# A change to a kernel

A Trainium2 kernel in raw Bass. Each change is traced through the code before it is run; then its result is given, and at the end why.

## The inputs

From the reference program:

~~~python
D_MODEL = 1024
BATCH = 1
SEQ = 256
DEPTH = 1
EPS = 1e-6
ROPE_THETA = 500000.0
Q_BLOCK = 128
MLA_HEADS = 8
MLA_Q_LORA = 256
MLA_KV_LORA = 128
MLA_NOPE = 64
MLA_ROPE = 32
MLA_V = 64
DSA_HEADS = 8
DSA_HEAD_DIM = 64
DSA_ROT = DSA_HEAD_DIM // 4
IDX_HEADS = 8
IDX_DIM = 64
IDX_ROT = IDX_DIM // 4
TOPK_MAX = 256
N_EXPERTS = 32
TOP_K = 4
D_FF = 1024
SWIGLU_LIMIT = 7.0
SWIGLU_ALPHA = 1.702
EXPERT_BLOCK = 256
IN_SPLITS = (MLA_Q_LORA, MLA_KV_LORA, MLA_ROPE,
             DSA_HEADS * DSA_HEAD_DIM, DSA_HEAD_DIM, DSA_HEAD_DIM,
             IDX_HEADS * IDX_DIM, IDX_DIM, IDX_HEADS,
             D_MODEL, D_MODEL)
D_IN = 256 + 128 + 32 + 512 + 64 + 64 + 512 + 64 + 8 + D_MODEL + D_MODEL
kernel_name = 'hybrid_mla_dsa_gated_moe_block'
_drawn_inputs = setup_inputs
def setup_inputs(seed: int = 0) -> dict:
    key = jax.random.key(seed)
    ks = jax.random.split(key, 20)
    f32 = jnp.float32
    L = DEPTH
    def nrm(k, shape, scale):
        return jax.random.normal(k, shape, f32) * scale
    def gain(k, shape):
        return 1.0 + 0.1 * jax.random.normal(k, shape, f32)
    return {
        'x': nrm(ks[0], (BATCH, SEQ, D_MODEL), 1.0),
        'positions': jnp.tile(jnp.arange(SEQ, dtype=jnp.int32)[None, :], (BATCH, 1)),
        'attn_norm_g': gain(ks[1], (L, D_MODEL)),
        'w_in': nrm(ks[2], (L, D_MODEL, D_IN), D_MODEL ** -0.5),
        'mla_q_norm_g': gain(ks[3], (L, MLA_Q_LORA)),
        'mla_w_uq': nrm(ks[4], (L, MLA_Q_LORA, MLA_HEADS * (MLA_NOPE + MLA_ROPE)), MLA_Q_LORA ** -0.5),
        'mla_kv_norm_g': gain(ks[5], (L, MLA_KV_LORA)),
        'mla_w_ukv': nrm(ks[6], (L, MLA_KV_LORA, MLA_HEADS * (MLA_NOPE + MLA_V)), MLA_KV_LORA ** -0.5),
        'w_branch_mla': nrm(ks[7], (L, MLA_HEADS * MLA_V, D_MODEL), (MLA_HEADS * MLA_V) ** -0.5),
        'w_branch_dsa': nrm(ks[8], (L, DSA_HEADS * DSA_HEAD_DIM, D_MODEL), (DSA_HEADS * DSA_HEAD_DIM) ** -0.5),
        'w_out': nrm(ks[9], (L, D_MODEL, D_MODEL), D_MODEL ** -0.5),
        'ffn_norm_g': gain(ks[10], (L, D_MODEL)),
        'router_w': nrm(ks[11], (L, D_MODEL, N_EXPERTS), D_MODEL ** -0.5),
        'router_b': nrm(ks[12], (L, N_EXPERTS), 0.01),
        'w_gate_up': nrm(ks[13], (L, N_EXPERTS, D_MODEL, 2 * D_FF), D_MODEL ** -0.5),
        'b_gate_up': nrm(ks[14], (L, N_EXPERTS, 2 * D_FF), 0.02),
        'w_down': nrm(ks[15], (L, N_EXPERTS, D_FF, D_MODEL), D_FF ** -0.5),
        'b_down': nrm(ks[16], (L, N_EXPERTS, D_MODEL), 0.02),
        'final_norm_g': gain(ks[17], (D_MODEL,)),
    }
def setup_inputs(seed=0):
    import zlib
    import numpy as np
    out = dict(_drawn_inputs(seed))
    spreads = {}
    factors = {'b_gate_up': 5.161, 'b_down': 5.973}
    for name, (base, spread) in spreads.items():
        noise = np.random.default_rng([zlib.crc32(name.encode()), seed]).standard_normal(out[name].shape)
        drawn = base * np.exp(spread * noise) if base else spread * noise
        out[name] = __import__('jax').numpy.asarray(drawn.astype(out[name].dtype))
    for name, factor in factors.items():
        out[name] = (out[name] * factor).astype(out[name].dtype)
    return out
~~~

## The kernel

This version passes the check below. Parts that the changes do not touch are left out, as marked.

~~~python
from contextlib import ExitStack
import numpy as np
import concourse.bass as bass
from concourse import mybir
ALU = mybir.AluOpType
ACT = mybir.ActivationFunctionType
AXX = mybir.AxisListType.X
F32 = mybir.dt.float32
F32R = mybir.dt.float32r
I32 = mybir.dt.int32
P = 128
TOKENS, D = 256, 1024
TT = TOKENS // P
EPS = 1e-6
THETA = 500000.0
NEG = -1.0e30
REMOVED = -3.0e38
HEADS = 8
Q_LORA, KV_LORA, NOPE, ROPE, V_DIM = 256, 128, 64, 32, 64
QK = NOPE + ROPE
HD, ROT = 64, 16
TOPK = min(256, TOKENS // 4)
GATES_AT = Q_LORA + KV_LORA + ROPE + 2 * HEADS * HD + 3 * HD + HEADS
D_IN = GATES_AT + 2 * D
C_QB = Q_LORA + KV_LORA + ROPE
C_KB = C_QB + HEADS * HD
C_QI = C_KB + 2 * HD
C_KI = C_QI + HEADS * HD
EXPERTS, EXP_K, FF = 32, 4, 1024
LIMIT, ALPHA = 7.0, 1.702
SLOTS = 64
CHUNKS = TOKENS // SLOTS
TABLE = EXPERTS * (CHUNKS + 1)
KC = D // P
BLK = 512
UNIT = KC * BLK
RING = 6
FRONT_UNITS = 13
GU_UNITS, DN_UNITS = 4, 2
UNITS = GU_UNITS + DN_UNITS
SLOTS_W = 2 * UNITS
ORDER = (6, 7, 1, 8, 2, 3, 4, 9, 10, 5, 0, 11)
Z_UNITS = [[(C_KB, 128), (C_KI, HD + HEADS)], [(C_QI, 512)], [(C_QB, 512)], [(0, C_QB)]]
BATCHES = [(0, (0, 2, 4, 6)), (0, (1, 3, 5, 7)),
           (1, (0, 2)), (1, (1, 3)), (1, (4, 6)), (1, (5, 7))]
WARM = (4, 10, 6, 4)
GATES_IDX = (3,)
GATES_ATT = (0, 1, 2, 3, 4, 5, 6, 7, 8, 9, 10)
CONST = {"ident": P, "ones": P, "slot": P, "before": P, "causal": P, "invfreq": ROPE // 2}
CONST_AT = {}
for _name, _n in CONST.items():
    CONST_AT[_name] = sum(CONST[k] for k in CONST_AT)
KEPT = CONST_AT["before"]
def constants():
    r = np.arange(P)
    part = {
        "ident": np.eye(P),
        "before": (r[:, None] < r[None, :]),
        "ones": np.ones((P, P)),
        "slot": np.broadcast_to(r[None, :] % SLOTS, (P, P)),
        "causal": np.where(r[None, :] <= r[:, None], 0.0, NEG),
        "invfreq": np.broadcast_to(
            (np.float32(THETA) ** (-np.arange(ROPE // 2, dtype=np.float32) / np.float32(ROPE // 2))), (P, ROPE // 2)),
    }
    return np.concatenate([part[k].astype(np.float32) for k in CONST], axis=1)
def build(nc, x, positions, attn_norm_g, w_in, mla_q_norm_g, mla_w_uq, mla_kv_norm_g, mla_w_ukv,
# ... lines 67 to 70 left out
    with ctx:
        def sb(name, shape, dt=F32, scope=ctx):
            return scope.enter_context(nc.sbuf_tensor(name, shape, dt))
        def sem(name):
            return ctx.enter_context(nc.semaphore(name))
        cst = sb("cst", [P, KEPT])
        xs = sb("x_res", [P, TT, D])
        bias_gu = sb("bias_gu", [P, EXPERTS, 16])
        stat = sb("stat", [P, 16])
# ... lines 80 to 83 left out
        def fb(name, shape, dt=F32):
            return sb(name, shape, dt, front)
# ... lines 86 to 121 left out
        bd = fb("bd", [EXPERTS, D])
        sq = fb("sq", [P, D])
        z_kv = sq[:, 0:TT * 200].rearrange("p (t n) -> p t n", t=TT)
        gateT = fb("gateT", [EXPERTS, BLK])
# ... lines 126 to 146 left out
        raw = sb("raw", [P, SLOTS_W, UNIT])
# ... lines 148 to 156 left out
        final_g = raw[:, ORDER[0], 0:D]
        B = [ctx.enter_context(nc.psum_tensor(f"bank{i}", [P, BLK], F32)) for i in range(8)]
        ZB, TB, SB, VB = B[0:2], B[2:4], B[4:6], B[6:8]
        TURN = TB + SB
        ACC, GU, PREP, DN = B[0:4], B[4:6], B[6], B[7]
        def const(name, rows=P):
            a = CONST_AT[name]
            if a < KEPT:
                return cst[0:rows, a:a + CONST[name]]
            return cst2[0:rows, a - KEPT:a - KEPT + CONST[name]]
# ... lines 167 to 172 left out
        SMALL = 16 * 6
# ... lines 174 to 251 left out
        gath_ev = sem("gath_ev")
        xT_ps = sem("xT_ps")
        xT_ok = sem("xT_ok")
        sc_ps = sem("sc_ps")
        sc_ok = sem("sc_ok")
        used = sem("used")
        glu_ps = sem("glu_ps")
        glu_ev = sem("glu_ev")
        lin_ev = sem("lin_ev")
        turn_ps = sem("turn_ps")
        bias_ok = sem("bias_ok")
        glu_ok = sem("glu_ok")
        lin_ok = sem("lin_ok")
        sig2_ok = sem("sig2_ok")
        prod_ok = sem("prod_ok")
        act_ok = sem("act_ok")
        dn_ev = sem("dn_ev")
        scat_ps = sem("scat_ps")
        y_ok = sem("y_ok")
        y_sq = sem("y_sq")
        y_ms = sem("y_ms")
        y_rt = sem("y_rt")
        o_ok = sem("o_ok")
        fin_r = sem("fin_r")
        w_in_v = w_in[0].rearrange("(p c) n -> p c n", c=KC)
        w_uq_v = mla_w_uq[0].rearrange("(p c) n -> p c n", c=2)
        w_ukv_v = mla_w_ukv[0]
        w_br_v = [w[0].rearrange("(c p) n -> p c n", p=P) for w in (w_branch_mla, w_branch_dsa)]
        w_out_v = w_out[0].rearrange("(c p) n -> p c n", p=P)
        w_gu_v = w_gate_up[0].rearrange("e (b p c) n -> e b p (c n)", b=2, c=4)
        w_dn_v = w_down[0].rearrange("e (b p c) n -> e b p (c n)", b=2, c=4)
        def unit(n):
            return front_raw[:, n % RING, :]
        def unit3(n, cols=BLK):
            return unit(n)[:, 0:KC * cols].rearrange("p (c n) -> p c n", c=KC)
        U_UP, U_G, U_BR, U_WO = 4, 5, 9, 11
        up_q = unit(U_UP)[:, 0:2 * HEADS * QK].rearrange("p (c n) -> p c n", c=2)
        up_kv = unit(U_UP)[:, 2 * HEADS * QK:2 * HEADS * QK + HEADS * (NOPE + V_DIM)]
        br_w = [unit(U_BR + i)[:, 0:4 * D].rearrange("p (c n) -> p c n", c=4) for i in range(2)]
        EXTRA = [16 if s in (0, U_UP % RING) else 0 for s in range(RING)]
        def landed_front(eng, n):
            eng.wait_ge(raw_in[n % RING], 16 * (n // RING + 1) + EXTRA[n % RING])
        def used_up(eng, n):
            if n < U_UP:
                eng.wait_ge(z_ps, 2 * n + 2)
            elif n == U_UP:
                eng.wait_ge(up_ps, 4)
            elif n < U_BR:
                eng.wait_ge(g_ps, 4 * (n - U_G + 1))
            elif n < U_WO:
                eng.wait_ge(br_ps, KC)
            else:
                eng.wait_ge(wo_ps, 3 + n - U_WO)
        FRONT_LOADS = [len([n for n in range(FRONT_UNITS) if n % RING == s]) for s in range(SLOTS_W)]
        def arrived(slot):
            return 16 * FRONT_LOADS[slot] + (EXTRA[slot] if slot < RING else 0)
        def landed_expert(eng, j, place):
            slot = ORDER[place % SLOTS_W]
            eng.wait_ge(raw_in[slot], 16 * j + (16 * (place // SLOTS_W + 1) + arrived(slot)))
            return raw[:, slot, :]
        def units_through_gate_up(i):
            if isinstance(i, int) and i == 0:
                return GU_UNITS
            return UNITS * i + (GU_UNITS - DN_UNITS)
        def units_through_down(i):
            return UNITS * i + (UNITS + GU_UNITS)
        mT = hT
        def stepper(eng, signal):
            n = [0]
            def step(ins):
                n[0] += 1
                ins.then_inc(signal, 1)
                eng.wait_ge(signal, n[0])
            return step
        block = ctx.enter_context(nc.Block())
        @block.sync
        def _(sp):
            sp.dma_start(cst[:, :], consts[:, 0:KEPT]).then_inc(cst_in, 16)
            for t in range(TT):
                sp.dma_start(xs[:, t, :], x[0, t * P:(t + 1) * P, :]).then_inc(x_in[t], 16)
            sp.dma_start(g_in[:, :], attn_norm_g[0].rearrange("(p c) -> p c", c=KC)).then_inc(early_in, 16)
            for t in range(TT):
# ... lines 334 to 336 left out
            def load_front(n):
# ... lines 338 to 343 left out
                elif n == 0:
                    at = 0
                    for c0, w in Z_UNITS[0]:
                        sp.dma_start(unit3(0, 200)[:, :, at:at + w], w_in_v[:, :, c0:c0 + w]).then_inc(done, 16)
                        at += w
                elif n == U_UP:
# ... lines 350 to 359 left out
            def load_gate_up(e, u, slot):
                sp.dma_start(raw[:, slot, :], w_gu_v[e, u // 2, :, u % 2 * UNIT:(u % 2 + 1) * UNIT]).then_inc(raw_in[slot], 16)
            def load_down(e, u, slot):
                sp.dma_start(raw[:, slot, :], w_dn_v[e, u]).then_inc(raw_in[slot], 16)
            load_front(0)
            load_front(1)
# ... lines 366 to 373 left out
            sp.dma_start(g_tok[:, :, :], ffn_norm_g[0].rearrange("(h p c) -> p h c", h=2, c=4)).then_inc(bd_in, 16)
            sp.dma_start(bd[:, :], b_down[0]).then_inc(bd_in, 16)
            for n in range(4, FRONT_UNITS):
                load_front(n)
# ... lines 378 to 400 left out
            load_gate_up(2, 1, ORDER[11])
            def load_round(j, last):
                even = sp.snap((2 * j) % EXPERTS)
                odd = sp.snap((2 * j + 1) % EXPERTS)
                even_last = sp.snap((2 * j + (EXPERTS - 1)) % EXPERTS)
                even_next = sp.snap((2 * j + 2) % EXPERTS)
                def load(k, start, e, u):
                    sp.wait_ge(used, SLOTS_W * j + (k + 1 - SLOTS_W))
                    start(e, u, ORDER[k])
                load(0, load_gate_up, even, 2)
# ... lines 411 to 426 left out
            load_round(pairs - 1, True)
            sp.wait_ge(used, SLOTS_W * pairs + (1 - SLOTS_W))
            for n in range(2):
                sp.dma_start(final_g[:, n * BLK:(n + 1) * BLK],
                             final_norm_g[n * BLK:(n + 1) * BLK].partition_broadcast(P)).then_inc(final_in, 16)
            for t in range(TT):
                for n in range(2):
                    at = slice(n * BLK, (n + 1) * BLK)
                    sp.wait_ge(o_ok, 2 * t + n + 1)
                    sp.dma_start(out[0, t * P:(t + 1) * P, at], xs[:, t, at]).then_inc(out_done, 16)
            sp.wait_ge(out_done, 16 * 2 * TT)
        @block.tensor
        def _(pe):
            def gemm(o, lhs, rhs, n, start=True):
                for c in range(n):
                    mm = pe.matmul(o, lhs(c), rhs(c), start=start and c == 0, stop=c == n - 1)
                return mm
            def turned(o, src):
                return pe.transpose(o, src, ident)
# ... lines 446 to 454 left out
            for t in range(TT):
                mm = pe.matmul(B[6][:, t * P:(t + 1) * P], const("ones"), diag[:, t, :], start=True, stop=True)
            mm.then_inc(rstd_ps, 1)
            z_n = 0
            def z_unit(n):
# ... lines 460 to 462 left out
                for t in range(TT):
                    if z_n >= 2:
                        pe.wait_ge(z_ok, z_n - 1)
                    for c in range(KC):
                        if z_n == 0:
                            pe.wait_ge(hT_ok, c + 1)
                        mm = pe.matmul(ZB[t][:, 0:w], hT[:, c, t * P:(t + 1) * P], unit3(n, w)[:, c, :],
                                       start=c == 0, stop=c == KC - 1)
                    mm.then_inc(z_ps, 1)
                    z_n += 1
            def scores(b, q, k, signal):
                t, heads = BATCHES[b % 6]
                w = P * (t + 1)
                for m, h in enumerate(heads):
                    mm = pe.matmul(SB[b % 2][:, m * w:(m + 1) * w], q(h, t), k(h, w), start=True, stop=True)
                mm.then_inc(signal, 1)
            def pair_q(h, t):
                return qT[HD * (h % 2):HD * (h % 2) + HD, h // 2, t * P:(t + 1) * P]
            def pair_k(h, w):
                return kT[HD * (h % 2):HD * (h % 2) + HD, 0:w]
            def turn_pairs(zq, signal):
                for j in range(4):
                    for t in range(TT):
                        a = (j % 2) * TOKENS + t * P
                        tr = turned(TB[j // 2][:, a:a + P], zq[:, t, j * P:(j + 1) * P])
                    if j % 2:
                        tr.then_inc(signal, 1)
                for t in range(TT):
                    tr = turned(VB[0][:, t * P:(t + 1) * P], kk[:, t, :, :].rearrange("p a d -> p (a d)"))
                tr.then_inc(signal, 1)
            g_n = 0
            def gate_block():
# ... lines 495 to 503 left out
                mm = gemm(ZB[g_n % 2][:, 0:TOKENS], lambda c: unit3(n)[:, c, a:a + P], lambda c: hT[:, c, :], KC)
                mm.then_inc(g_ps, 1)
                g_n += 1
            z_unit(0)
# ... lines 508 to 545 left out
            for t in range(TT):
# ... lines 547 to 549 left out
                gemm(SB[0][:, 0:BLK], lambda c: c_qT[:, c, at], lambda c: up_q[:, c, 0:BLK], 2)
                gemm(SB[1][:, 0:256], lambda c: c_qT[:, c, at], lambda c: up_q[:, c, BLK:768], 2).then_inc(up_ps, 1)
                if t:
                    pe.wait_ge(up_a, 4)
                    pe.wait_ge(up_d, 2)
                for j in range(2):
                    mm = gemm(VB[j][:, :], lambda c: c_kvT[:, at], lambda c: up_kv[:, j * BLK:(j + 1) * BLK], 1)
                mm.then_inc(up_ps, 1)
            gate_block()
            gate_block()
# ... lines 560 to 573 left out
            def scores_of(b):
                if b >= 2:
                    pe.wait_ge(s_mx, b - 1)
                if b < 6:
                    scores(b, lambda h, t: qmT[:, h, t * P:(t + 1) * P], lambda h, w: kmT[:, h, 0:w], s_ps)
                else:
                    scores(b, pair_q, pair_k, s_ps)
            def turn_probs(b):
                pe.wait_ge(p_ok, b + 1)
                if b >= 2:
                    pe.wait_ge(pT_ok, b - 1)
                for m in range(4):
                    tr = turned(TB[b % 2][:, m * P:(m + 1) * P], prob[:, b % 2, m * P:(m + 1) * P])
                tr.then_inc(pT_ps, 1)
            def values(b):
# ... lines 589 to 592 left out
                for m in range(4):
# ... lines 594 to 597 left out
                    mm = pe.matmul(VB[t][half:half + V_DIM, (h // 2) * P:(h // 2 + 1) * P], v,
                                   probT[:, b % 2, m * P:(m + 1) * P], start=kt == 0, stop=kt == t)
                mm.then_inc(pv_ps, 1)
            pe.wait_ge(up_d, 4)
            pe.wait_ge(up_a, 8)
# ... lines 603 to 611 left out
            def branch(i, mc):
                o = (mlaT, dsaT)[i]
                return gemm(SB[mc % 2][:, i * TOKENS:(i + 1) * TOKENS],
                            lambda c: br_w[i][:, c, mc * P:(mc + 1) * P], lambda c: o[:, c, :], 4)
# ... lines 616 to 632 left out
            def project(t, n):
                for c in range(KC):
                    if t == 0 and n == 0:
                        pe.wait_ge(br_ok, 2 * (c + 1))
                    mm = pe.matmul(B[2 * t + n][:, :], mT[:, c, t * P:(t + 1) * P], unit3(U_WO + n)[:, c, :],
                                   start=c == 0, stop=c == KC - 1)
                mm.then_inc(wo_ps, 1)
            def turn_x1(t):
                pe.wait_ge(x1_ok, 2 * t + 2)
                for c in range(KC):
                    tr = turned(B[4 + 2 * t + c // 4][:, (c % 4) * P:(c % 4 + 1) * P], xs[:, t, c:D:KC])
                    if c % 4 == 3:
                        tr.then_inc(x1T_ps, 1)
            def logits(t):
                gemm(B[3 * t][:, 0:EXPERTS], lambda c: x1T[:, c, t * P:(t + 1) * P],
                     lambda c: rw[:, c, :], KC).then_inc(lg_ps, 1)
            def stay_warm(n):
                for _ in range(n):
                    pe.matmul(B[1][:, 0:P], const("ones"), ident, start=True, stop=True)
# ... lines 652 to 671 left out
            pe.matmul(B[7][:, 64:96], ones, sel[:, 0, :], start=True, stop=False)
            pe.matmul(B[7][:, 64:96], ones, sel[:, 1, :], start=False, stop=True).then_inc(pos_ps, 1)
            pe.wait_ge(gate_ok, 1)
            for t in range(TT):
                tr = pe.transpose(B[2][0:EXPERTS, t * P:(t + 1) * P], gate[:, t, :], ident)
            tr.then_inc(gT_ps, 1)
            def gather():
                for t in range(TT):
                    for half in range(2):
                        mm = pe.matmul(PREP[half * SLOTS:(half + 1) * SLOTS, :], onehot[:, t, :],
                                       xs[:, t, half * BLK:(half + 1) * BLK], start=t == 0, stop=t == TT - 1)
                mm.then_inc(gath_ps, 1)
            def turn_tokens(i):
                pe.wait_ge(gath_ev, i + 1)
                for c in range(4):
                    tr = turned(PREP[:, c * P:(c + 1) * P], ev[:, c:BLK:4])
                tr.then_inc(xT_ps, 1)
            stay_warm(WARM[2])
            pe.wait_ge(hot_ok, 1)
            gather()
            turn_tokens(0)
            stay_warm(WARM[3])
            pe.wait_ge(n_ok, 1)
            pairs = pe.value_load(n_items[0:1, 1:2], min_val=EXPERTS // 2 - 2, max_val=EXPERTS * CHUNKS // 2 - 2) + 2
            def turn_scatter(i):
                pe.wait_ge(gated_ok, i + 1)
                for t in range(TT):
                    tr = turned(PREP[:, t * P:(t + 1) * P], gated[:, t, :])
                tr.then_inc(sc_ps, 1)
            def scatter(i):
                pe.wait_ge(sc_ok, i + 1)
                pe.wait_ge(dn_ev, i + 1)
                for t in range(TT):
                    for half in range(2):
                        rows = slice(half * SLOTS, (half + 1) * SLOTS)
                        mm = pe.matmul(ACC[2 * t + half][:, :], scat[rows, t * P:(t + 1) * P], ev[rows, :],
                                       start=False, stop=True, skip_group_check=True)
                    mm.then_inc(scat_ps, 1)
            def start_sums():
                pe.wait_ge(gT_ok, 1)
                pe.wait_ge(bd_in, 32)
                for t in range(TT):
                    for n in range(2):
                        pe.matmul(ACC[2 * t + n][:, :], gateT[:, t * P:(t + 1) * P], bd[:, n * BLK:(n + 1) * BLK],
                                       start=True, stop=True)
            def gate_up(j, odd, u):
                i = 2 * j + odd
                first = isinstance(i, int) and i == 0
                if u == 0:
                    pe.wait_ge(xT_ok, i + 1)
                    if not first:
                        pe.wait_ge(bias_ok, 2 * i)
                w = landed_expert(pe, j, u if first else UNITS * odd - DN_UNITS + u)
                last = u == GU_UNITS - 1
                for k in range(2):
                    b, c = u // 2, 2 * (u % 2) + k
                    for pair in range(2):
                        for half in range(2):
                            at = k * 2 * FF + pair * FF + half * BLK
                            mm = pe.matmul(GU[pair][half * SLOTS:(half + 1) * SLOTS, :], xT[:, c, b, :],
                                           w[:, at:at + BLK], start=u == 0 and k == 0, stop=last and k == 1)
                        if last and k == 1 and pair == 0:
                            mm.then_inc(glu_ps, 1)
                mm.then_inc(used, 1)
            def down(j, odd, u, last=False):
                i = 2 * j + odd
                pe.wait_ge(act_ok, i + 1)
                if u == 0 and (not isinstance(i, int) or i > 0):
                    pe.wait_ge(dn_ev, i)
                w = landed_expert(pe, j, UNITS * odd + (GU_UNITS if last else UNITS + GU_UNITS - DN_UNITS) + u)
                for c in range(4):
                    for half in range(2):
                        at = c * D + half * BLK
                        mm = pe.matmul(DN[half * SLOTS:(half + 1) * SLOTS, :], actT[:, c, u, :], w[:, at:at + BLK],
                                       start=u == 0 and c == 0, stop=u == DN_UNITS - 1 and c == 3)
                mm.then_inc(used, 1)
            def turn(i):
                for pair in range(2):
                    pe.wait_ge((glu_ev, lin_ev)[pair], i + 1)
                    for c in range(4):
                        tr = turned(GU[pair][:, c * P:(c + 1) * P], ev_gu[:, pair, c:BLK:4])
                    tr.then_inc(turn_ps, 1)
            def next_tokens(i):
                pe.wait_ge(hot_ok, i + 2)
                if not isinstance(i, int) or i > 1:
                    pe.wait_ge(sc_ok, i - 1)
                gather()
            for u in range(GU_UNITS):
                gate_up(0, 0, u)
            next_tokens(0)
            start_sums()
            turn(0)
            turn_tokens(1)
            for u in range(GU_UNITS):
                gate_up(0, 1, u)
            next_tokens(1)
            down(0, 0, 0)
            turn(1)
            turn_tokens(2)
            down(0, 0, 1)
            with pe.Fori(1, pairs) as j:
                for odd in range(2):
                    i = 2 * j + odd
                    gate_up(j, odd, 0)
                    turn_scatter(i - 2)
                    gate_up(j, odd, 1)
                    scatter(i - 2)
                    gate_up(j, odd, 2)
                    gate_up(j, odd, 3)
                    next_tokens(i)
                    down(j + (odd - 1), 1 - odd, 0)
                    turn(i)
                    turn_tokens(i + 1)
                    down(j + (odd - 1), 1 - odd, 1)
            items = 2 * pairs
            pe.wait_ge(xT_ok, items + 1)
            turn_scatter(items - 2)
            scatter(items - 2)
            down(pairs - 1, 1, 0, last=True)
            turn_scatter(items - 1)
            down(pairs - 1, 1, 1, last=True)
            scatter(items - 1)
        @block.scalar
        def _(act):
            step = stepper(act, act_step)
            act.wait_ge(one_ok, 1)
            step(act.activation(stat[:, 15:16], stat[:, 14:15], ACT.Sqrt))
            for t in range(TT):
                act.wait_ge(x_in[t], 16)
                step(act.activation(sgT[:, 0:2, :, :].rearrange("p c a t -> p (c a t)"),
                                    xs[:, t, :], ACT.Square, accum_out=stat[:, t:t + 1]))
            act.copy(stat[:, 6:7], stat[:, 1:2]).then_inc(x_sq, 1)
            act.wait_ge(x_ms, 1)
            act.activation(stat[:, 4:6], stat[:, 2:4], ACT.Sqrt).then_inc(x_rt, 1)
            act.wait_ge(ang_ok, 1)
            act.activation(trig[:, :, :, :], ang[:, :, :, :], ACT.Sin).then_inc(trig_ok, 1)
            z_out = [lambda t: z_kv[:, t, :], lambda t: z_qi[:, t, :], lambda t: z_qb[:, t, :], lambda t: z_ml[:, t, :]]
            def z_evac(n):
                w = sum(c for _, c in Z_UNITS[n])
                for t in range(TT):
                    act.wait_ge(z_ps, 2 * n + t + 1)
                    act.copy(z_out[n](t), ZB[t][:, 0:w]).then_inc(z_ok, 1)
# ... lines 814 to 823 left out
            def gate_evac():
                nonlocal g_n
                act.wait_ge(g_ps, g_n + 1)
                act.copy(sgT[:, g_n % KC, g_n // KC, :], ZB[g_n % 2][:, 0:TOKENS]).then_inc(g_ok, 1)
                g_n += 1
            for b in range(6):
                act.wait_ge(idx_ps, b + 1)
                if b >= 2:
                    act.wait_ge(idx_ac, b - 1)
                act.activation(prob[:, b % 2, :], SB[b % 2][:, :], ACT.Relu, scale=HD ** -0.5).then_inc(idx_rl, 1)
                if b in GATES_IDX:
                    gate_evac()
# ... lines 836 to 852 left out
            for t in range(TT):
                act.wait_ge(up_ps, 2 * t + 1)
                q_flat = q_ml[:, t, :, :].rearrange("p h d -> p (h d)")
                act.activation(q_flat[:, 0:BLK], SB[0][:, :], ACT.Copy, scale=stat[:, 11 + t:12 + t]).then_inc(up_a, 1)
                act.activation(q_flat[:, BLK:768], SB[1][:, 0:256], ACT.Copy, scale=stat[:, 11 + t:12 + t]).then_inc(up_a, 1)
                act.wait_ge(up_ps, 2 * t + 2)
                for j in range(2):
                    src = VB[j][:, :].rearrange("p (h d) -> p h d", h=4)
                    act.activation(k_ml[:, t, 4 * j:4 * j + 4, 0:NOPE], src[:, :, 0:NOPE], ACT.Copy,
                                   scale=stat[:, 13 + t:14 + t]).then_inc(up_a, 1)
            gate_evac()
            gate_evac()
# ... lines 865 to 867 left out
            def exps(b):
                t, heads = BATCHES[b % 6]
                w = P * (t + 1)
                act.wait_ge(s_mx, b + 1)
                for m in range(len(heads)):
                    ex = act.activation(prob[:, b % 2, m * w:(m + 1) * w], prob[:, b % 2, m * w:(m + 1) * w], ACT.Exp,
                                        bias=mx[:, b % 2, m:m + 1], accum_out=den[:, b % 2, m:m + 1])
                ex.then_inc(p_ex, 1)
            def out_of(b):
                if b % 6 in (1, 5):
                    act.wait_ge(pv_ps, b + 1)
                    t = BATCHES[b % 6][0]
                    to = mlaT if b < 6 else dsaT
                    act.copy(to[:, :, t * P:(t + 1) * P], VB[t][:, :].rearrange("p (j q) -> p j q", j=4)).then_inc(pv_ok, 1)
# ... lines 882 to 895 left out
            def x1T_out(j):
                t, a = j // 2, (j % 2) * 4
                act.wait_ge(x1T_ps, j + 1)
                act.copy(x1T[:, a:a + 4, t * P:(t + 1) * P], B[4 + j][:, :].rearrange("p (c t) -> p c t", c=4)).then_inc(x1T_ok, 1)
# ... lines 900 to 913 left out
            act.wait_ge(gT_ps, 1)
            act.copy(gateT[:, 0:TOKENS], B[2][0:EXPERTS, 0:TOKENS]).then_inc(gT_ok, 1)
            def tokens_out(i):
                act.wait_ge(gath_ps, i + 1)
                act.copy(ev[:, :], PREP[:, :]).then_inc(gath_ev, 1)
            tokens_out(0)
            act.wait_ge(n_ok, 1)
            items = act.value_load(n_items[0:1, 0:1], min_val=EXPERTS - 2, max_val=EXPERTS * CHUNKS - 2) + 2
            def scatter_out(i):
                act.wait_ge(sc_ps, i + 1)
                act.copy(scat, PREP[:, 0:TOKENS]).then_inc(sc_ok, 1)
            def glu_out(i):
                act.wait_ge(glu_ps, i + 1)
                if not isinstance(i, int) or i > 0:
                    act.wait_ge(act_ok, i)
                act.copy(ev_gu[:, 0, :], GU[0][:, :]).then_inc(glu_ev, 1)
            def sigmoid(i):
                act.wait_ge(glu_ok, i + 1)
                act.activation(sig, glu, ACT.Sigmoid, scale=ALPHA).then_inc(sig2_ok, 1)
            def down_out(down_done):
                act.wait_ge(used, down_done)
                act.copy(ev[:, :], DN[:, :]).then_inc(dn_ev, 1)
            glu_out(0)
            tokens_out(1)
            sigmoid(0)
            glu_out(1)
            tokens_out(2)
            sigmoid(1)
            down_out(units_through_down(0))
            with act.Fori(2, items) as i:
                scatter_out(i - 2)
                glu_out(i)
                tokens_out(i + 1)
                sigmoid(i)
                down_out(units_through_down(i - 1))
            scatter_out(items - 2)
            scatter_out(items - 1)
            down_out(UNITS * items)
            step(act.activation(stat[:, 15:16], const("ones")[:, 0:1], ACT.Sqrt))
            for t in range(TT):
                act.wait_ge(y_ok, 2 * t + 2)
                act.activation(raw[:, ORDER[10 + t], 0:D], xs[:, t, :], ACT.Square, accum_out=stat[:, t:t + 1]).then_inc(y_sq, 1)
                act.wait_ge(y_ms, t + 1)
                act.activation(stat[:, 4 + t:5 + t], stat[:, 2 + t:3 + t], ACT.Sqrt).then_inc(y_rt, 1)
        @block.vector
        def _(dve):
            step = stepper(dve, dve_step)
            def rotate(view, heads, half, every):
                ta, tb = (x[:, :, 0:heads, 0:2 * half] for x in (ropa, ropb))
                shape = [P, TT, heads, half]
                cos = trig[:, 0, :, 0:16:every].unsqueeze(2).to_broadcast(shape)
                sin = trig[:, 1, :, 0:16:every].unsqueeze(2).to_broadcast(shape)
                neg = nsin[:, :, 0:16:every].unsqueeze(2).to_broadcast(shape)
                x1, x2 = view[:, :, :, 0:half], view[:, :, :, half:2 * half]
                dve.tensor_tensor(ta[:, :, :, 0:half], x1, cos, ALU.mult)
                dve.tensor_tensor(ta[:, :, :, half:2 * half], x2, cos, ALU.mult)
                dve.tensor_tensor(tb[:, :, :, 0:half], x2, neg, ALU.mult)
                step(dve.tensor_tensor(tb[:, :, :, half:2 * half], x1, sin, ALU.mult))
                return dve.tensor_tensor(view, ta, tb, ALU.add)
            dve.memset(stat[:, 14:15], 1.0).then_inc(one_ok, 1)
            dve.wait_ge(x_sq, 1)
            dve.tensor_scalar(stat[:, 2:4], stat[:, 0:2], 1.0 / D, EPS, ALU.mult, ALU.add).then_inc(x_ms, 1)
            dve.wait_ge(x_rt, 1)
            step(dve.reciprocal(stat[:, 0:2], stat[:, 4:6]))
            dve.wait_ge(cst_in, 16)
            for t in range(TT):
                dve.tensor_scalar(diag[:, t, :], ident, stat[:, t:t + 1], None, ALU.mult).then_inc(diag_ok, 1)
            dve.wait_ge(rstd_ps, 1)
            dve.wait_ge(early_in, 48)
# ... lines 983 to 1007 left out
            dve.wait_ge(trig_ok, 1)
            dve.tensor_scalar(nsin[:, :, :], trig[:, 1], -1.0, None, ALU.mult).then_inc(nsin_ok, 1)
            dve.wait_ge(nsin_ok, 1)
            dve.wait_ge(z_ok, 2)
# ... lines 1012 to 1061 left out
            step(dve.tensor_scalar(stat[:, 7:9], stat[:, 7:9], 1.0 / Q_LORA, EPS, ALU.mult, ALU.add))
            dve.tensor_scalar(stat[:, 9:11], stat[:, 9:11], 1.0 / KV_LORA, EPS, ALU.mult, ALU.add).then_inc(c_ms, 1)
            for c in range(2):
                dve.wait_ge(c_ps, 1)
                last = dve.tensor_scalar(c_qT[:, c, :], TB[0][:, c * TOKENS:(c + 1) * TOKENS], g_q[:, c:c + 1], None, ALU.mult)
            last.then_inc(c_ok, 1)
            dve.wait_ge(c_ps, 2)
            dve.tensor_scalar(c_kvT[:, :], TB[1][:, 0:TOKENS], g_kv[:, 0:1], None, ALU.mult).then_inc(c_ok, 1)
            dve.wait_ge(c_rt, 1)
            dve.reciprocal(stat[:, 11:15], stat[:, 7:11]).then_inc(c_rs, 1)
# ... lines 1072 to 1075 left out
            for t in range(TT):
                dve.wait_ge(up_ps, 2 * t + 2)
                dve.wait_ge(up_a, 4 * t + 4)
                for j in range(2):
                    src = VB[j][:, :].rearrange("p (h d) -> p h d", h=4)
                    dve.tensor_scalar(v_ml[:, t, 4 * j:4 * j + 4, :], src[:, :, NOPE:NOPE + V_DIM],
                                      stat[:, 13 + t:14 + t], None, ALU.mult).then_inc(up_d, 1)
            for j in range(4):
                dve.wait_ge(mT_ps, 2 * j + 2)
                dve.tensor_copy(kmT[:, 2 * j:2 * j + 2, :].rearrange("p h t -> p (h t)"), TURN[(2 * j + 1) % 4][0:QK, :]).then_inc(mk_ok, 1)
            def masked(b):
# ... lines 1087 to 1103 left out
                step(dve.tensor_reduce(mx[:, b % 2, 0:n], pr, AXX, ALU.max))
                dve.tensor_scalar(mx[:, b % 2, 0:n], mx[:, b % 2, 0:n], -1.0, None, ALU.mult).then_inc(s_mx, 1)
            def normalised(b):
                t, heads = BATCHES[b % 6]
                w, n = P * (t + 1), len(heads)
                pr = prob[:, b % 2, :].rearrange("p (h k) -> p h k", h=n)
                dve.wait_ge(p_ex, b + 1)
                step(dve.reciprocal(den[:, b % 2, 0:n], den[:, b % 2, 0:n]))
                dve.tensor_tensor(pr, pr, den[:, b % 2, 0:n].unsqueeze(2).to_broadcast([P, n, w]), ALU.mult).then_inc(p_ok, 1)
# ... lines 1113 to 1128 left out
            def residual(t):
                for n in range(2):
                    dve.wait_ge(wo_ps, 2 * t + n + 1)
                    at = slice(n * BLK, (n + 1) * BLK)
                    dve.tensor_tensor(xs[:, t, at], xs[:, t, at], B[2 * t + n][:, :], ALU.add).then_inc(x1_ok, 1)
            def mean(t):
                dve.wait_ge(f_sq, t + 1)
                dve.tensor_scalar(stat[:, 2 + t:3 + t], stat[:, t:t + 1], 1.0 / D, EPS, ALU.mult, ALU.add).then_inc(f_ms, 1)
            def root(t):
                dve.wait_ge(f_rt, t + 1)
                step(dve.reciprocal(stat[:, t:t + 1], stat[:, 4 + t:5 + t]))
            def route(t):
                step(dve.scalar_tensor_tensor(out=lg[:, t, :], in0=B[3 * t][:, 0:EXPERTS],
                                              scalar=stat[:, t:t + 1], in1=rb[:, :], op0=ALU.mult, op1=ALU.add))
                step(dve.max(top8[:, t, :], lg[:, t, :]))
                dve.tensor_scalar(r_s[:, t, 0:1], top8[:, t, 0:1], -1.0, None, ALU.mult).then_inc(lg_mx, 1)
                thr = top8[:, t, EXP_K - 1:EXP_K]
                dve.tensor_scalar(sel[:, t, :], lg[:, t, :], thr, 0.0, ALU.is_gt, ALU.add, accum_out=r_s[:, t, 1:2])
# ... lines 1147 to 1176 left out
            for c in range(CHUNKS + 1):
                last = dve.tensor_scalar(posc[:, :, c * EXPERTS:(c + 1) * EXPERTS], pm[:, :, :], -1.0 - SLOTS * c, None, ALU.add)
            step(last)
            def pick_tokens(i):
                for t in range(TT):
                    hot = dve.tensor_scalar(onehot[:, t, :], const("slot")[:, 0:SLOTS], posc[:, t, bass.ds(i, 1)],
                                            stat[:, t:t + 1], ALU.is_equal, ALU.mult)
                hot.then_inc(hot_ok, 1)
            def weigh_tokens(i):
                for t in range(TT):
                    gd = dve.tensor_scalar(gated[:, t, :], const("slot"), posc[:, t, bass.ds(i, 1)],
                                           gates[:, t, bass.ds(i, 1)], ALU.is_equal, ALU.mult)
                gd.then_inc(gated_ok, 1)
            pick_tokens(0)
            step(dve.tensor_reduce(r_s[:, 0, 0:1], B[7][:, 64:96], AXX, ALU.max))
            for c in range(1, CHUNKS):
                last = dve.tensor_scalar(r_s[:, 0, c:c + 1], r_s[:, 0, 0:1], float(SLOTS * c), float(EXPERTS), ALU.is_gt, ALU.mult)
            step(last)
            step(dve.tensor_reduce(r_s[:, 0, 0:1], r_s[:, 0, 1:4], AXX, ALU.add))
            dve.tensor_scalar(n_items[:, 0:1], r_s[:, 0, 0:1], float(EXPERTS - 2), None, ALU.add)
            dve.tensor_scalar(n_items[:, 1:2], r_s[:, 0, 0:1], 0.5, float(EXPERTS // 2 - 2), ALU.mult, ALU.add).then_inc(n_ok, 1)
            dve.wait_ge(n_ok, 1)
            items = dve.value_load(n_items[0:1, 0:1], min_val=EXPERTS - 2, max_val=EXPERTS * CHUNKS - 2) + 2
            def next_tokens(i):
                dve.wait_ge(gath_ps, i + 1)
                pick_tokens(i + 1)
            def tokens_in(i):
                dve.wait_ge(xT_ps, i + 1)
                dve.tensor_tensor(xT[:, :, :, :], PREP[:, :].rearrange("p (c h s) -> p c h s", c=4, h=2),
                                  g_tok[:, :, :].rearrange("p h c -> p c h").unsqueeze(3).to_broadcast([P, 4, 2, SLOTS]),
                                  ALU.mult).then_inc(xT_ok, 1)
            def activate(i):
                e = i % EXPERTS if isinstance(i, int) else dve.snap(i % EXPERTS)
                def add_bias(pair):
                    dve.wait_ge(turn_ps, 2 * i + (pair + 1))
                    dve.tensor_tensor(gub[:, pair, :].rearrange("p (j s) -> p j s", s=SLOTS),
                                      GU[pair][:, :].rearrange("p (j s) -> p j s", s=SLOTS),
                                      bias_gu[:, bass.ds(e, 1), 8 * pair:8 * pair + 8].rearrange("p a j -> p (a j)")
                                      .unsqueeze(2).to_broadcast([P, 8, SLOTS]), ALU.add).then_inc(bias_ok, 1)
                    dve.wait_ge(bias_ok, 2 * i + (pair + 1))
                dve.wait_ge(used, units_through_gate_up(i))
                dve.tensor_copy(ev_gu[:, 1, :], GU[1][:, :]).then_inc(lin_ev, 1)
                add_bias(0)
                dve.tensor_scalar(glu, glu, LIMIT, None, ALU.min).then_inc(glu_ok, 1)
                tokens_in(i + 1)
                add_bias(1)
                dve.tensor_scalar(lin, lin, LIMIT, -LIMIT, ALU.min, ALU.max).then_inc(lin_ok, 1)
                dve.wait_ge(glu_ok, i + 1)
                dve.wait_ge(lin_ok, i + 1)
                dve.scalar_tensor_tensor(out=lin, in0=lin, scalar=1.0, in1=glu, op0=ALU.add, op1=ALU.mult).then_inc(prod_ok, 1)
            def product(i):
                dve.wait_ge(prod_ok, i + 1)
                dve.wait_ge(sig2_ok, i + 1)
                if not isinstance(i, int) or i > 0:
                    dve.wait_ge(used, units_through_down(i - 1))
                dve.tensor_tensor(actT[:, :, :, :].rearrange("p c h s -> p (c h s)"), lin, sig, ALU.mult).then_inc(act_ok, 1)
            dve.wait_ge(bd_in, 32)
            tokens_in(0)
            next_tokens(0)
            activate(0)
            product(0)
            next_tokens(1)
            activate(1)
            product(1)
            weigh_tokens(0)
            with dve.Fori(2, items) as i:
                next_tokens(i)
                activate(i)
                product(i)
                dve.wait_ge(scat_ps, 2 * i - 2)
                weigh_tokens(i - 1)
            dve.wait_ge(scat_ps, 2 * items - 2)
            weigh_tokens(items - 1)
            dve.wait_ge(final_in, 32)
            for t in range(TT):
                dve.wait_ge(scat_ps, 2 * items + (t - 1))
                for n in range(2):
                    at = slice(n * BLK, (n + 1) * BLK)
                    dve.tensor_tensor(xs[:, t, at], xs[:, t, at], ACC[2 * t + n][:, :], ALU.add).then_inc(y_ok, 1)
            for t in range(TT):
                dve.wait_ge(y_sq, t + 1)
                dve.tensor_scalar(stat[:, 2 + t:3 + t], stat[:, t:t + 1], 1.0 / D, EPS, ALU.mult, ALU.add).then_inc(y_ms, 1)
                dve.wait_ge(y_rt, t + 1)
                dve.reciprocal(stat[:, t:t + 1], stat[:, 4 + t:5 + t]).then_inc(fin_r, 1)
                dve.wait_ge(fin_r, t + 1)
                for n in range(2):
                    at = slice(n * BLK, (n + 1) * BLK)
                    dve.scalar_tensor_tensor(out=xs[:, t, at], in0=xs[:, t, at], scalar=stat[:, t:t + 1], in1=final_g[:, at],
                                             op0=ALU.mult, op1=ALU.mult).then_inc(o_ok, 1)
        @block.gpsimd
        def _(pool):
            step = stepper(pool, pool_step)
            def rotate(view, heads, half, every):
                ta, tb = (x[:, :, 0:heads, 0:2 * half] for x in (ropc, ropd))
                shape = [P, TT, heads, half]
                cos = trig[:, 0, :, 0:16:every].unsqueeze(2).to_broadcast(shape)
                sin = trig[:, 1, :, 0:16:every].unsqueeze(2).to_broadcast(shape)
                neg = nsin[:, :, 0:16:every].unsqueeze(2).to_broadcast(shape)
                x1, x2 = view[:, :, :, 0:half], view[:, :, :, half:2 * half]
                pool.tensor_tensor(ta[:, :, :, 0:half], x1, cos, ALU.mult)
                pool.tensor_tensor(ta[:, :, :, half:2 * half], x2, cos, ALU.mult)
                pool.tensor_tensor(tb[:, :, :, 0:half], x2, neg, ALU.mult)
                step(pool.tensor_tensor(tb[:, :, :, half:2 * half], x1, sin, ALU.mult))
                return pool.tensor_tensor(view, ta, tb, ALU.add)
            pool.wait_ge(nsin_ok, 1)
            pool.wait_ge(z_ok, 6)
            step(rotate(z_qb[:, :, :].rearrange("p t (h d) -> p t h d", h=HEADS)[:, :, :, 0:ROT], HEADS, ROT // 2, 2))
            step(rotate(z_kv[:, :, 0:HD].unsqueeze(2)[:, :, :, 0:ROT], 1, ROT // 2, 2))
            pool.wait_ge(qi_ps, 3)
            for t in range(TT):
                last = pool.tensor_copy(kk[:, t, :, :], z_kv[:, t, 0:HD].unsqueeze(1).to_broadcast([P, 2, HD]))
            last.then_inc(qb_rot, 1)
            pool.wait_ge(z_ok, 8)
            pool.wait_ge(c_sq, 1)
            pool.wait_ge(idx_ac, 6)
            step(rotate(z_ml[:, :, Q_LORA + KV_LORA:C_QB].unsqueeze(2), 1, ROPE // 2, 1))
            for t in range(TT):
                last = pool.tensor_copy(k_ml[:, t, :, NOPE:QK],
                                        z_ml[:, t, Q_LORA + KV_LORA:C_QB].unsqueeze(1).to_broadcast([P, HEADS, ROPE]))
            step(last)
            pool.wait_ge(up_a, 8)
            rotate(q_ml[:, :, :, NOPE:QK], HEADS, ROPE // 2, 1).then_inc(ml_rot, 1)
_INS = ['x', 'positions', 'attn_norm_g', 'w_in', 'mla_q_norm_g', 'mla_w_uq', 'mla_kv_norm_g', 'mla_w_ukv',
        'w_branch_mla', 'w_branch_dsa', 'w_out', 'ffn_norm_g', 'router_w', 'router_b',
        'w_gate_up', 'b_gate_up', 'w_down', 'b_down', 'final_norm_g']
def kernel(**inputs):
# ... lines 1303 to 1306 left out
    for name in _INS + ['consts']:
        a = constants() if name == 'consts' else np.ascontiguousarray(inputs[name])
        arrays[f"in_{name}"] = a
        args.append(nc.dram_tensor(f"in_{name}", a.shape, mybir.dt.from_np(a.dtype), kind="ExternalInput").ap())
    args.append(nc.dram_tensor("out_y", (1, TOKENS, D), F32, kind="ExternalOutput").ap())
# ... lines 1312 to 1315 left out
~~~

## The check

Each version is built for the chip and then run in the instruction-level simulator with its race detector on. The run must end, and the outputs must be finite and agree with the reference within bounds. A version can fail by a data race, a semaphore race, a deadlock, NaN or inf, wrong values, a read of memory that it has not written, or a refusal by the build. The simulator fills memory that was never written with NaN and refuses most reads of bytes that still belong to an earlier tile.

## Change 1, to the kernel above

~~~diff
--- before.py
+++ after.py
@@ -267,7 +267,9 @@
         act_ok = sem("act_ok")
         dn_ev = sem("dn_ev")
         scat_ps = sem("scat_ps")
-        y_ok = sem("y_ok")
+        sums_ok = sem("sums_ok")
+        x1_in = sem("x1_in")
+        yg_ok = sem("yg_ok")
         y_sq = sem("y_sq")
         y_ms = sem("y_ms")
         y_rt = sem("y_rt")
@@ -712,8 +714,9 @@
                 pe.wait_ge(bd_in, 32)
                 for t in range(TT):
                     for n in range(2):
-                        pe.matmul(ACC[2 * t + n][:, :], gateT[:, t * P:(t + 1) * P], bd[:, n * BLK:(n + 1) * BLK],
+                        mm = pe.matmul(ACC[2 * t + n][:, :], gateT[:, t * P:(t + 1) * P], bd[:, n * BLK:(n + 1) * BLK],
                                        start=True, stop=True)
+                mm.then_inc(sums_ok, 1)
             def gate_up(j, odd, u):
                 i = 2 * j + odd
                 first = isinstance(i, int) and i == 0
@@ -769,23 +772,35 @@
             turn(1)
             turn_tokens(2)
             down(0, 0, 1)
-            with pe.Fori(1, pairs) as j:
-                for odd in range(2):
-                    i = 2 * j + odd
-                    gate_up(j, odd, 0)
-                    turn_scatter(i - 2)
-                    gate_up(j, odd, 1)
-                    scatter(i - 2)
-                    gate_up(j, odd, 2)
-                    gate_up(j, odd, 3)
-                    next_tokens(i)
-                    down(j + (odd - 1), 1 - odd, 0)
-                    turn(i)
-                    turn_tokens(i + 1)
-                    down(j + (odd - 1), 1 - odd, 1)
+            pe.wait_ge(x1_in, 2 * TT)
+            def item(j, odd):
+                i = 2 * j + odd
+                gate_up(j, odd, 0)
+                turn_scatter(i - 2)
+                gate_up(j, odd, 1)
+                scatter(i - 2)
+                gate_up(j, odd, 2)
+                gate_up(j, odd, 3)
+                next_tokens(i)
+                down(j + (odd - 1), 1 - odd, 0)
+                turn(i)
+                turn_tokens(i + 1)
+                down(j + (odd - 1), 1 - odd, 1)
+            with pe.Fori(1, pairs - 1) as j:
+                item(j, 0)
+                item(j, 1)
+            item(pairs - 1, 0)
             items = 2 * pairs
-            pe.wait_ge(xT_ok, items + 1)
+            gate_up(pairs - 1, 1, 0)
+            turn_scatter(items - 3)
+            gate_up(pairs - 1, 1, 1)
+            scatter(items - 3)
+            gate_up(pairs - 1, 1, 2)
+            gate_up(pairs - 1, 1, 3)
+            down(pairs - 1, 0, 0)
+            turn(items - 1)
             turn_scatter(items - 2)
+            down(pairs - 1, 0, 1)
             scatter(items - 2)
             down(pairs - 1, 1, 0, last=True)
             turn_scatter(items - 1)
@@ -940,19 +955,27 @@
             tokens_out(2)
             sigmoid(1)
             down_out(units_through_down(0))
-            with act.Fori(2, items) as i:
+            with act.Fori(2, items - 1) as i:
                 scatter_out(i - 2)
                 glu_out(i)
                 tokens_out(i + 1)
                 sigmoid(i)
                 down_out(units_through_down(i - 1))
+            scatter_out(items - 3)
+            glu_out(items - 1)
             scatter_out(items - 2)
+            sigmoid(items - 1)
+            down_out(units_through_down(items - 2))
             scatter_out(items - 1)
             down_out(UNITS * items)
             step(act.activation(stat[:, 15:16], const("ones")[:, 0:1], ACT.Sqrt))
             for t in range(TT):
-                act.wait_ge(y_ok, 2 * t + 2)
-                act.activation(raw[:, ORDER[10 + t], 0:D], xs[:, t, :], ACT.Square, accum_out=stat[:, t:t + 1]).then_inc(y_sq, 1)
+                act.wait_ge(scat_ps, 2 * items + (t - 1))
+                for n in range(2):
+                    if n:
+                        act.wait_ge(yg_ok, 2 * t + 1)
+                    act.activation(raw[:, ORDER[10 + n], t * BLK:(t + 1) * BLK], ACC[2 * t + n][:, :], ACT.Square,
+                                   scale=D ** -0.5, accum_out=stat[:, 7 + 2 * t + n:8 + 2 * t + n]).then_inc(y_sq, 1)
                 act.wait_ge(y_ms, t + 1)
                 act.activation(stat[:, 4 + t:5 + t], stat[:, 2 + t:3 + t], ACT.Sqrt).then_inc(y_rt, 1)
         @block.vector
@@ -1205,7 +1228,7 @@
                 dve.tensor_tensor(xT[:, :, :, :], PREP[:, :].rearrange("p (c h s) -> p c h s", c=4, h=2),
                                   g_tok[:, :, :].rearrange("p h c -> p c h").unsqueeze(3).to_broadcast([P, 4, 2, SLOTS]),
                                   ALU.mult).then_inc(xT_ok, 1)
-            def activate(i):
+            def activate(i, last=False):
                 e = i % EXPERTS if isinstance(i, int) else dve.snap(i % EXPERTS)
                 def add_bias(pair):
                     dve.wait_ge(turn_ps, 2 * i + (pair + 1))
@@ -1218,7 +1241,8 @@
                 dve.tensor_copy(ev_gu[:, 1, :], GU[1][:, :]).then_inc(lin_ev, 1)
                 add_bias(0)
                 dve.tensor_scalar(glu, glu, LIMIT, None, ALU.min).then_inc(glu_ok, 1)
-                tokens_in(i + 1)
+                if not last:
+                    tokens_in(i + 1)
                 add_bias(1)
                 dve.tensor_scalar(lin, lin, LIMIT, -LIMIT, ALU.min, ALU.max).then_inc(lin_ok, 1)
                 dve.wait_ge(glu_ok, i + 1)
@@ -1236,33 +1260,52 @@
             activate(0)
             product(0)
             next_tokens(1)
+            dve.wait_ge(sums_ok, 1)
+            for t in range(TT):
+                for n in range(2):
+                    at = slice(n * BLK, (n + 1) * BLK)
+                    dve.tensor_tensor(ACC[2 * t + n][:, :], ACC[2 * t + n][:, :], xs[:, t, at], ALU.add).then_inc(x1_in, 1)
+            weigh_tokens(0)
             activate(1)
             product(1)
-            weigh_tokens(0)
-            with dve.Fori(2, items) as i:
+            with dve.Fori(2, items - 1) as i:
                 next_tokens(i)
+                dve.wait_ge(scat_ps, 2 * i - 2)
+                weigh_tokens(i - 1)
                 activate(i)
                 product(i)
-                dve.wait_ge(scat_ps, 2 * i - 2)
-                weigh_tokens(i - 1)
+            dve.wait_ge(scat_ps, 2 * items - 4)
+            weigh_tokens(items - 2)
+            activate(items - 1, last=True)
+            product(items - 1)
             dve.wait_ge(scat_ps, 2 * items - 2)
             weigh_tokens(items - 1)
             dve.wait_ge(final_in, 32)
-            for t in range(TT):
+            def with_gain(t):
                 dve.wait_ge(scat_ps, 2 * items + (t - 1))
-                for n in range(2):
+                for n in (1, 0):
                     at = slice(n * BLK, (n + 1) * BLK)
-                    dve.tensor_tensor(xs[:, t, at], xs[:, t, at], ACC[2 * t + n][:, :], ALU.add).then_inc(y_ok, 1)
-            for t in range(TT):
-                dve.wait_ge(y_sq, t + 1)
-                dve.tensor_scalar(stat[:, 2 + t:3 + t], stat[:, t:t + 1], 1.0 / D, EPS, ALU.mult, ALU.add).then_inc(y_ms, 1)
+                    if n == 0:
+                        dve.wait_ge(y_sq, 2 * t + 1)
+                    dve.tensor_tensor(xs[:, t, at], ACC[2 * t + n][:, :], final_g[:, at], ALU.mult).then_inc(yg_ok, 1)
+            def mean_square(t):
+                dve.wait_ge(y_sq, 2 * t + 2)
+                dve.tensor_scalar(stat[:, 2 + t:3 + t], stat[:, 7 + 2 * t:8 + 2 * t], stat[:, 8 + 2 * t:9 + 2 * t], EPS,
+                                  ALU.add, ALU.add).then_inc(y_ms, 1)
+            def scaled(t):
                 dve.wait_ge(y_rt, t + 1)
                 dve.reciprocal(stat[:, t:t + 1], stat[:, 4 + t:5 + t]).then_inc(fin_r, 1)
                 dve.wait_ge(fin_r, t + 1)
+                dve.wait_ge(yg_ok, 2 * t + 2)
                 for n in range(2):
                     at = slice(n * BLK, (n + 1) * BLK)
-                    dve.scalar_tensor_tensor(out=xs[:, t, at], in0=xs[:, t, at], scalar=stat[:, t:t + 1], in1=final_g[:, at],
-                                             op0=ALU.mult, op1=ALU.mult).then_inc(o_ok, 1)
+                    dve.tensor_scalar(xs[:, t, at], xs[:, t, at], stat[:, t:t + 1], None, ALU.mult).then_inc(o_ok, 1)
+            with_gain(0)
+            mean_square(0)
+            with_gain(1)
+            scaled(0)
+            mean_square(1)
+            scaled(1)
         @block.gpsimd
         def _(pool):
             step = stepper(pool, pool_step)
~~~

### Trace

1. Hunks in order.
 - Semaphores: `y_ok` goes; `sums_ok`, `x1_in`, `yg_ok` come in.
 - `start_sums`: its last matmul increments `sums_ok`; banks ACC = B[0:4].
 - PE loop: waits `x1_in` for 4, loops j over 1..pairs-2, then `item(pairs - 1, 0)` and a hand-written last item with no further gather. Touches PREP, GU, DN, ACC, `ev`, `scat`.
 - ACT loop: stops at items-2, with a hand-written tail; the final squares read ACC and write `raw[:, ORDER[10 + n], ...]` and `stat` 7..10.
 - DVE `activate`: `last` skips `tokens_in`.
 - DVE main: adds `xs` into ACC, moves `weigh_tokens` before `activate`, shortens the loop, and has a new finish.

2. Semaphores and names. Two more are held in net. Printed uses of `y_ok` are all replaced. `sums_ok` is incremented by PE alone, `x1_in` and `yg_ok` by DVE alone, so no wait can be met by a different engine's increments.

3. Seeding ACC from DVE. Does a DVE write survive a later `start=False` matmul? `start_sums` writes all 512 columns and 128 partitions of each ACC bank with `start=True`. The Trainium skill's page on PSUM says a matmul write sets the bits, VectorE writes leave them alone, and a following matmul without `first_mm` adds where the bit is set. So `scatter(0)` adds onto gateT·bd + x1. The add has one PSUM input and an fp32 output, which is legal. Ordering: `dve.wait_ge(sums_ok, 1)` fires on the last of the four matmuls, and MATMULs complete in order; `pe.wait_ge(x1_in, 2 * TT)` needs all 4 adds. Between these, PE writes only GU, PREP and DN, and the last `stay_warm` on B[1] is before `start_sums`. No bank is shared in that window.

4. Does the prelude deadlock? DVE reaches the sums wait after `product(0)` and `next_tokens(1)`. `product(0)` needs `turn(0)`, which already follows `start_sums`. `next_tokens(1)` waits `gath_ps` 2, met by PE's `next_tokens(0)`. PE's `next_tokens(1)` wants `hot_ok` 3, given by that same DVE call. PE's `turn(1)` wants `lin_ev` 2 from `activate(1)`, which follows the adds without needing PE's `x1_in` wait. PE then passes that wait. Closed.

5. Moved `weigh_tokens`. Middle trip i=10: DVE waits `scat_ps` 18 before `weigh_tokens(9)`. `scatter(8)` brings 2·9 = 18. PE reaches `scatter(8)` in item 10 after `gate_up(…,1)`. Its needs: `xT_ok` 11 and `bias_ok` 20, both from `activate(9)`; `gated_ok` 9 from `weigh_tokens(8)` in DVE trip 9; `sc_ok` 9 from ACT trip 10's first call; `dn_ev` 9 from ACT trip 9's `down_out(units_through_down(8))`, served by `down` of item 8 in PE item 9. None requires DVE's `activate(10)`. First trip i=2: `scat_ps` 2 from `scatter(0)`, with `gated_ok` 1 from the early `weigh_tokens(0)`. The overwrite of `gated` follows `scatter(i-2)`, which is behind `turn_scatter(i-2)` on PE. Fine. The declaration of `gated` is left out, so whether it shares bytes with something else cannot be seen; `gates` and `posc` were completed before `step(last)`.

6. Counts at the end with items = 32, pairs = 16. PE loop runs j=1..14 (items 2..29), `item(15, 0)` is item 30, the tail is item 31. Gathers: one for 0, then `next_tokens` 0..30, so 32. DVE picks: 0, then `next_tokens` 0..30, so `hot_ok` 32, and PE's last wait is 32. ACT `tokens_out`: 0, 1, 2, then 3..31. `tokens_in`: 0, then i+1 for i=0..30, so `xT_ok` 32, which is what `gate_up(15,1,0)` waits for. `glu_out`, `sigmoid` and `activate` each cover 0..31. `scatter_out`: 0..28 in the loop, then 29, 30, 31. `down_out`: 0, 1..29, 30, 31. `turn_scatter`/`scatter`: 0..28 in items 2..30, then 29, 30, 31. All match.

7. Wait order in the tail. PE: `gate_up` 0, `turn_scatter(29)`, `gate_up` 1, `scatter(29)` (needs `sc_ok` 30, `dn_ev` 30). `down_out(29)` is at the end of ACT's trip 30 and waits `used` 6·29+10 = 184; PE after item 30's `down` of item 29 has 31·6-2 = 184. `gate_up` 2, 3 bring 188; DVE's `units_through_gate_up(31)` = 186+2 = 188. DVE first waits `scat_ps` 60 = 2·30, given by `scatter(29)`, then `weigh_tokens(30)`, then `activate(31)`. `down(15,0,0)` needs `act_ok` 31. `turn(31)` needs `glu_ev` 32; ACT does `scatter_out(29)`, then `glu_out(31)`. Then `turn_scatter(30)` with `gated_ok` 31; ACT `scatter_out(30)`; `sigmoid(31)` from `glu_ok` 32, after `turn(31)`; `down(15,0,1)` brings `used` 190 = 6·30+10, which `down_out(30)` and `product(31)` wait for. `scatter(30)` gets `dn_ev` 31, `scat_ps` 62 = 2·32-2 frees `weigh_tokens(31)`. Last `down` needs `act_ok` 32, and `down_out` waits 192. No cycle.

8. Buffers after removing `pe.wait_ge(xT_ok, items + 1)`. That wait protected PREP from the dropped gather. Now PREP before `turn_scatter(29)`: DVE's read of tokens 31 is closed by `xT_ok` 32 in `gate_up`. Before `turn_scatter(30)`: ACT's copy of 29 is closed by `sc_ok` 30 in `scatter(29)`. Before `turn_scatter(31)`: `sc_ok` 31 in `scatter(30)`. ACT rewrites `scat` only after a transpose that follows the previous reader of `scat` on PE. `ev`: `down_out(30)` follows `used` 190, after `scatter(29)`; `down_out(31)` follows `used` 192, after `scatter(30)`. DN is guarded by `dn_ev` 31 in the last `down`.

9. Weight units. The order of `used` increments stays gate_up odd (places 4..7), down even (8, 9), last down (10, 11). Place arguments and loads are unchanged as printed; the body of `load_round` is partly left out. `raw` slots ORDER[10] and ORDER[11] are scratch after `scat_ps` 63, when both last downs are complete; `final_g` is in ORDER[0]. Squares write columns 0:512 and 512:1024, in range.

10. Final banks. ACT reads ACC[0] while DVE reads ACC[1]; reads against reads would collide too. DVE's n=0 waits `y_sq` 1, ACT's n=1 waits `yg_ok` 1, so they swap in turn. For t=1 the values are `y_sq` 3 and `yg_ok` 3. With t=0 in progress PE may write ACC[2:4]: other banks. Cycle check: DVE `mean_square(0)` needs `y_sq` 2, ACT's after `yg_ok` 1; ACT's t=1 needs `y_ms` 1, given before `with_gain(1)`; `scaled(0)` needs `y_rt` 1, given before ACT's t=1; `mean_square(1)` needs `y_sq` 4, after `yg_ok` 3. It ends.

11. Numbers. Square with scale 1024^-0.5 sums to the half mean; columns 7+8 (9+10) plus EPS give the mean square. The earlier users of `stat` 7..14 are long ordered before. The `accum_out` reuse of stale columns matches the overwrite form: `stat[:, t]` was reused this way for a new sum. `xs` becomes y·g, then times reciprocal root; same product. `stat[:, t]` is rewritten after the last pick. The in-place scale waits `yg_ok` 2t+2, and `fin_r` covers the scalar. Overwriting `xs` follows the last gather on PE through `scat_ps`. Output DMAs wait `o_ok` in order t, n.

12. Weighing: every new wait has a matching earlier increment, and no unordered access was found. The riskiest new access is DVE's write into the ACC banks, closed by `dve.wait_ge(sums_ok, 1)` and `pe.wait_ge(x1_in, 2 * TT)` together with the set written bits. The unseen placement of `gated` leaves some doubt. The forecast is a pass.

Verdict before the run: it passes the check (chance of passing: 87 in 100).

### Result

The version passed the check. It also gave the right result on a Trainium2 chip.

## Why change 1 passed

A near version failed with a data race:

~~~text
PsumBankConflict: PSUM bank conflict (core 0): Activation READ(bank0) and the earlier DVE READ(bank0) both use PSUM bank 0, partitions 0-31, and nothing orders them: the earlier instruction is DVE instruction #635 and engine Activation is only synchronized with DVE instructions through #634.
Prior Instruction I-2832 : DVE TensorTensor wait:S[scat_ps]>=R[DVE_tmp_2829] out=[dt.float32@x_res_set:[[2048, 128], [1, 512]]] in=[dt.float32@bank0_set:[[512, 128], [1, 512]], dt.float32@raw_set+24576:[[49152, 128], [1, 512]]] op=AluOpType.mult 
[cut]
~~~

From that version to this one (the hunks that bear on the fault; 3 others are left out):

~~~diff
--- before.py
+++ after.py
@@ -973,4 +973,6 @@
                 act.wait_ge(scat_ps, 2 * items + (t - 1))
                 for n in range(2):
+                    if n:
+                        act.wait_ge(yg_ok, 2 * t + 1)
                     act.activation(raw[:, ORDER[10 + n], t * BLK:(t + 1) * BLK], ACC[2 * t + n][:, :], ACT.Square,
                                    scale=D ** -0.5, accum_out=stat[:, 7 + 2 * t + n:8 + 2 * t + n]).then_inc(y_sq, 1)
@@ -1282,8 +1284,9 @@
             def with_gain(t):
                 dve.wait_ge(scat_ps, 2 * items + (t - 1))
-                for n in range(2):
+                for n in (1, 0):
                     at = slice(n * BLK, (n + 1) * BLK)
-                    last = dve.tensor_tensor(xs[:, t, at], ACC[2 * t + n][:, :], final_g[:, at], ALU.mult)
-                last.then_inc(yg_ok, 1)
+                    if n == 0:
+                        dve.wait_ge(y_sq, 2 * t + 1)
+                    dve.tensor_tensor(xs[:, t, at], ACC[2 * t + n][:, :], final_g[:, at], ALU.mult).then_inc(yg_ok, 1)
             def mean_square(t):
                 dve.wait_ge(y_sq, 2 * t + 2)
@@ -1294,5 +1297,5 @@
                 dve.reciprocal(stat[:, t:t + 1], stat[:, 4 + t:5 + t]).then_inc(fin_r, 1)
                 dve.wait_ge(fin_r, t + 1)
-                dve.wait_ge(yg_ok, t + 1)
+                dve.wait_ge(yg_ok, 2 * t + 2)
                 for n in range(2):
                     at = slice(n * BLK, (n + 1) * BLK)
~~~

The most fragile place is the finish, where ACT's `Square` and DVE's `with_gain` both read the ACC banks. Each starts on `scat_ps` reaching `2 * items + (t - 1)`, which orders PE against them but not them against each other.

In the near version `with_gain` went `for n in range(2)`, and ACT had no `yg_ok` wait. Both engines therefore read `ACC[0]` first. The message names that pair: an Activation read of bank 0 and DVE instruction #635, `op=AluOpType.mult`, from bank 0 and `raw_set+24576` into `x_res_set`. 24576 is 6 × 4096, the slot `ORDER[0]` that holds `final_g`, so #635 is the n=0 half for t=0. ACT was synchronized only through #634.

Here DVE goes `for n in (1, 0)`, so ACT holds bank 0 while DVE holds bank 1. They then swap: DVE's n=0 read waits `dve.wait_ge(y_sq, 2 * t + 1)`, and ACT's n=1 read waits `act.wait_ge(yg_ok, 2 * t + 1)`. For t=1 both values are 3, on banks 2 and 3. `scaled` waits `yg_ok` at `2 * t + 2`, since each half now increments.

The rule comes from the message and the Trainium skill's PSUM page: two engines may not access one bank and quadrant at once, reads against reads included.

The trace in hindsight. The forecast was right. Step 10 decided it: it saw that reads against reads collide and closed both banks with the `y_sq` and `yg_ok` waits, and checked that the swap cannot deadlock. Steps 3 and 8 closed the seeded sums and the PREP reuse.



Steps 6 and 7 recount correctly for 32 items: 32 gathers, `used` at 184, 188, 190 and 192, `scat_ps` at 60 and 62.

Step 5 left the placement of `gated` open and step 9 left the body of `load_round` open, both on left-out lines. The simulator pass shows no detected conflict or wrong value there. The stated chip result also shows that the DVE seed in ACC is accumulated onto correctly.

To carry over. When a change makes two engines read the same PSUM banks and quadrants directly after one shared producer wait, check that semaphores order the two readers bank by bank, because unordered reads of one bank and quadrant by two engines conflict as well.
